# A change to a kernel

A Trainium2 kernel in raw Bass. Each change is traced through the code before it is run; then its result is given, and at the end why.

## The inputs

From the reference program:

~~~python
D_MODEL = 1024
BATCH = 1
SEQ = 256
DEPTH = 2
DEC_BATCH = 8
DEC_SEQ = 8
PAST_LEN = 2048
PAGE_SIZE = 128
N_MIXERS = 2
N_LAYERS_A = (DEPTH + 1) // 2
N_LAYERS_B = DEPTH // 2
A_HEADS = 8
A_KEY = 128
A_VAL = D_MODEL // A_HEADS
B_HEADS = 4
B_KEY = D_MODEL // 2 // B_HEADS
B_VAL = D_MODEL // B_HEADS
B_GATE_RANK = 16
B_GATE_NORMALIZER = 16.0
CHUNK = 16
MEM_LEN = 256
X_HEADS = 4
X_HEAD_DIM = D_MODEL // X_HEADS
N_EXPERTS = 16
N_GROUPS = 4
EXPERTS_PER_GROUP = N_EXPERTS // N_GROUPS
TOP_K = 2
D_EXPERT = 512
DN_ALPHA = (2 * DEPTH) ** 0.25
DN_BETA = (8 * DEPTH) ** -0.25
LN_EPS = 1e-5
RMS_EPS = 1e-6
A_IN = 2 * A_HEADS * A_KEY + A_HEADS * A_VAL + D_MODEL
B_IN = 2 * B_HEADS * B_KEY + B_HEADS * B_VAL + D_MODEL + B_GATE_RANK
kernel_name = "hgrn2_gla_memxattn_grouped_moe_step"
F32 = jnp.float32
_drawn_inputs = setup_inputs
def setup_inputs(seed: int = 0) -> dict:
    key = jax.random.key(seed)
    ks = iter(jax.random.split(key, 32))
    def nrm(shape, scale):
        return jax.random.normal(next(ks), shape, F32) * scale
    D = D_MODEL
    return {
        "x_prompt": nrm((BATCH, SEQ, D), 1.0),
        "x_sample": nrm((DEC_BATCH, DEC_SEQ, D), 1.0),
        "state_hgrn": nrm((N_LAYERS_A, DEC_BATCH, A_HEADS, A_KEY, A_VAL), 0.5),
        "state_gla": nrm((N_LAYERS_B, DEC_BATCH, B_HEADS, B_KEY, B_VAL), 1.0),
        "cache_mem_k": nrm((DEPTH, DEC_BATCH, MEM_LEN, X_HEADS, X_HEAD_DIM), 1.0),
        "cache_mem_v": nrm((DEPTH, DEC_BATCH, MEM_LEN, X_HEADS, X_HEAD_DIM), 1.0),
        "mem_prompt": nrm((BATCH, MEM_LEN, D), 1.0),
        "hgrn_w_in": nrm((N_LAYERS_A, D, A_IN), D ** -0.5),
        "hgrn_lb_logits": nrm((DEPTH + 1, A_HEADS * A_KEY), 0.1),
        "hgrn_norm_g": 1.0 + nrm((N_LAYERS_A, A_VAL), 0.02),
        "hgrn_w_out": nrm((N_LAYERS_A, A_HEADS * A_VAL, D), DN_BETA * (A_HEADS * A_VAL) ** -0.5),
        "gla_w_in": nrm((N_LAYERS_B, D, B_IN), D ** -0.5),
        "gla_w_gk2": nrm((N_LAYERS_B, B_GATE_RANK, B_HEADS * B_KEY), B_GATE_RANK ** -0.5),
        "gla_b_gk2": nrm((N_LAYERS_B, B_HEADS * B_KEY), 0.02),
        "gla_norm_g": 1.0 + nrm((N_LAYERS_B, B_VAL), 0.02),
        "gla_w_out": nrm((N_LAYERS_B, B_HEADS * B_VAL, D), DN_BETA * (B_HEADS * B_VAL) ** -0.5),
        "xattn_w_q": nrm((DEPTH, D, D), D ** -0.5),
        "xattn_w_kv": nrm((DEPTH, D, 2 * D), D ** -0.5),
        "xattn_w_o": nrm((DEPTH, D, D), DN_BETA * D ** -0.5),
        "router_w": nrm((D, N_EXPERTS), D ** -0.5),
        "router_bias": nrm((N_EXPERTS,), 0.01),
        "moe_w_gate": nrm((DEPTH, N_EXPERTS, D, D_EXPERT), D ** -0.5),
        "moe_w_up": nrm((DEPTH, N_EXPERTS, D, D_EXPERT), D ** -0.5),
        "moe_w_down": nrm((DEPTH, N_EXPERTS, D_EXPERT, D), DN_BETA * D_EXPERT ** -0.5),
        "ln_g": 1.0 + nrm((DEPTH, 3, D), 0.02),
        "ln_b": nrm((DEPTH, 3, D), 0.02),
    }
def setup_inputs(seed=0):
    import zlib
    import numpy as np
    out = dict(_drawn_inputs(seed))
    spreads = {}
    factors = {'hgrn_norm_g': 3.232, 'gla_b_gk2': 6.455, 'gla_norm_g': 8.0}
    for name, (base, spread) in spreads.items():
        noise = np.random.default_rng([zlib.crc32(name.encode()), seed]).standard_normal(out[name].shape)
        drawn = base * np.exp(spread * noise) if base else spread * noise
        out[name] = __import__('jax').numpy.asarray(drawn.astype(out[name].dtype))
    for name, factor in factors.items():
        out[name] = (out[name] * factor).astype(out[name].dtype)
    return out
~~~

## The kernel

This version passes the check below. Parts that the changes do not touch are left out, as marked.

~~~python
from contextlib import ExitStack
import concourse.bass as bass
from concourse import mybir
F32 = mybir.dt.float32
F32R = mybir.dt.float32r
I32 = mybir.dt.int32
U32 = mybir.dt.uint32
ACT = mybir.ActivationFunctionType
ALU = mybir.AluOpType
AX_X = mybir.AxisListType.X
P = 128
D = 1024
KT = D // P
# ... lines 14 to 17 left out
TILES = 3
# ... lines 19 to 29 left out
NB = 512
# ... lines 31 to 43 left out
MR, MH = 8, 4
# ... lines 45 to 111 left out
    return range(X_AFTER.index(db) * n, X_AFTER.index(db) * n + n) if db in X_AFTER else ()
def turn_bank(u, kt):
    return (2, 3, 6, 7)[kt % 4] if u else kt % 4
def live(t):
# ... lines 116 to 121 stand in the diff
    return static if groups is None else groups * per + static
def decoder_step(nc, a):
    with ExitStack() as ctx:
        def sb(name, shape, dt=F32):
            return ctx.enter_context(nc.sbuf_tensor(name, shape, dt))
# ... lines 127 to 135 left out
        xt_hi = sb("xt_hi", [P, KT, TILES * P], F32R)
        xt_lo = sb("xt_lo", [P, KT, TILES * P], F32R)
        ln_gb = sb("ln_gb", [P, 2, D])
        ident = sb("ident", [P, P])
# ... lines 140 to 142 left out
        before = sb("before", [P, P])
# ... lines 144 to 171 left out
        ps = ctx.enter_context(nc.psum_tensor("ps", [P, 8, 512], F32))
# ... lines 173 to 180 left out
        for l in range(LAYERS):
            H, V, VB, _ = mixer_shape(l)
# ... lines 183 to 231 left out
        xt_ps, xt_h, xt_l, xt_pad = sem("xt_ps"), sem("xt_h"), sem("xt_l"), sem("xt_pad")
# ... lines 233 to 304 left out
        def _(sp):
            def load(k, groups, src, dst=None):
# ... lines 307 to 314 left out
                sp.dma_start(raw[:, slot_of(k)] if dst is None else dst, src).then_inc(loaded[slot_of(k)], 16)
# ... lines 316 to 323 left out
            def dense(first, last, groups):
                for k in range(first, last):
                    l = 0 if k < CHUNKS0 else 1
                    n = k - keys_no(l)
                    if 0 <= n < KV_CHUNKS:
                        kind, n = ("k", n) if n < BATCHES else ("v", n - BATCHES + NH)
                        load(k, groups, memory(l, kind, n), raw[:, slot_of(k)].rearrange("p (t u) c -> p t u c", u=2))
                        if (kind, n) == ("k", 3):
                            values(l, 0)
                        elif (kind, n) == ("k", BATCHES - 1):
                            values(l, 1)
                            values(l, 2)
                        elif (kind, n) == ("v", 4):
                            sp.wait_ge(at_sc, 4 * l + 3)
                            values(l, 5)
                    else:
                        k2 = k - l * KV_CHUNKS - (KV_CHUNKS if n >= KV_CHUNKS else 0)
                        w, col = block_source(k2 // 2)
                        load(k, groups, chunk_of(w, col, k2 % 2))
                        if n == KV_CHUNKS + 1:
                            sp.wait_ge(at_sc, 4 * l + 4)
                            for n in range(6, BATCHES):
                                values(l, n)
            def group(l, base, groups, g, first):
                order = [4, 5, 6, 7, 0, 1, 2, 3] + list(range(MR, GCH)) if first else range(GCH)
                for j in order:
# ... lines 350 to 359 left out
                    elif first and j < NR:
                        sp.wait_ge(w_used, at(base - NR + j + 1, groups, GCH))
                    else:
                        sp.wait_ge(w_used, at(base + j - MR + 1, groups, GCH))
# ... lines 364 to 376 left out
            for l in range(LAYERS):
                H, V, VB, _ = mixer_shape(l)
# ... lines 379 to 414 left out
            for t in range(TILES):
                sp.wait_ge(ln_done, TILES * (3 * LAYERS - 1) + t + 1)
                rows = a["y_prompt"][0, t * P:(t + 1) * P, :] if t < 2 else a["y_sample"].rearrange("b t c -> (b t) c")
                sp.dma_start(rows, x[0:live(t), t, :]).then_inc(y_out, 16)
# ... lines 419 to 424 left out
        def _(pool):
# ... lines 426 to 562 left out
            for l in range(LAYERS):
                H, V, VB, _ = mixer_shape(l)
# ... lines 565 to 591 left out
        def _(act):
            splits = [0]
            def split(k, groups):
# ... lines 595 to 605 left out
                nc.scalar.activation(hi_at(hi_slot(k)), raw_at(r), ACT.Copy).then_inc(w_high, 1)
            def split_expert(l, j, g, first):
                base = CHUNKS0 if l == 0 else CHUNKS1
                act.wait_ge(loaded[j % MR], at(16 * moe_loads_of(l, j), g, 16 * GCH // MR))
                act.wait_ge(w_used, at(base if first and j < MH else base + j - MH + 1, g, GCH))
                nc.scalar.activation(hi_at(j % MH), raw_at(j % MR), ACT.Copy).then_inc(w_high, 1)
            def split_next(n, g):
# ... lines 613 to 615 left out
                nc.scalar.activation(hi_at(hi_slot(k)), raw_at(slot_of(k)), ACT.Copy).then_inc(w_high, 1)
# ... lines 617 to 624 left out
            def transposed(u, hi, tiles, kts):
                for kt in kts:
                    act.wait_ge(xt_ps, 8 * u + kt + 1)
                    nc.scalar.activation(hi[:, kt, 0:tiles * P], ps[:, turn_bank(u, kt), 0:tiles * P], ACT.Copy).then_inc(xt_h, 1)
            def tile_rstd(q, t):
                act.wait_ge(ln_var, TILES * q + t + 1)
                rs = rstd[0:live(t), t:t + 1]
# ... lines 632 to 634 left out
            def tile_sums(l, t, added):
                n, q = live(t), 3 * l + 2
                act.wait_ge(mo[l]["read"], added)
                rows, aside = x[0:n, t, :], st_moe["h"][0:n].rearrange("p e f -> p (e f)")
                nc.scalar.activation(aside, rows, ACT.Copy, scale=-1.0 / D, accum_out=mean_var[0:n, t, 0:1]).then_inc(ln_mean, 1)
# ... lines 640 to 646 left out
            def turned(u, t):
                n = live(t)
                per = NB // n
                for half in range(KT // per):
                    act.wait_ge(xt_ps, turns(u, t) + half + 1)
                    nc.scalar.activation(xt_hi[:, per * half:per * (half + 1), t * P:t * P + n],
                                         ps[:, turn_bank0(u, t) + half, :].rearrange("p (k s) -> p k s", s=n), ACT.Copy).then_inc(xt_h, 1)
            def layer_norm(q, u, moe=False):
                def rows_hi(t):
                    act.wait_ge(ln_done, TILES * q + t + 1)
                    nc.scalar.activation(st_moe["xn_hi"][:, t, :], x[:, t, :], ACT.Copy).then_inc(mo[q // 3]["xh"], 1)
                tile_rstd(q, 0)
                tile_rstd(q, 1)
                if u:
                    turned(u, 0)
# ... lines 662 to 664 left out
                if u:
                    turned(u, 1)
                    turned(u, 2)
# ... lines 668 to 670 left out
            def gate_exps(l, c):
# ... lines 672 to 674 left out
                hs = slice(4 * c, 4 * c + 4)
# ... lines 676 to 682 left out
            def head_keys(l, h):
                m, n = st_mix[l], l * 8 + h
                act.wait_ge(hd_tr, n + 1)
                nc.scalar.activation(m["kt"][:, n % 2], ps[:, 2, 0:PROMPT], ACT.Copy).then_inc(hd_kt, 1)
                if h:
                    act.wait_ge(hd_km, n)
                nc.scalar.activation(high_low_keys(l)[0:96], ps[0:96, 2, PROMPT:2 * PROMPT].rearrange("p (f k) -> p f k", f=2), ACT.Copy).then_inc(hd_kh, 1)
            def head_rows(l, h):
                V, m, n = mixer_shape(l)[1], st_mix[l], l * 8 + h
                act.wait_ge(hd_in, n + 1)
                nc.scalar.activation(m["os"][:, 0], ps[:, 5, 0:2 * V], ACT.Copy).then_inc(hd_os, 1)
            def head_mid(l, h):
# ... lines 695 to 698 left out
                nc.scalar.activation(m["st"][:, n % 2, 0:V], ps[:, 3, 0:V], ACT.Copy).then_inc(hd_mid, 1)
# ... lines 700 to 707 left out
            def head_norm(l, h):
# ... lines 709 to 717 left out
                nc.scalar.activation(xt_hi[:, h * VB:(h + 1) * VB, 0:NT], m["y"][:], ACT.Copy).then_inc(hd_hi, 1)
            nc.scalar.preload_act_table_set("natural_log_exp_and_others")
            def memory_rows(t, half):
                act.wait_ge(xt_ps, 4 * t + 2 * half + 2)
                nc.scalar.activation(st_kv["mem_hi"][:, 4 * half:4 * half + 4, t * P:(t + 1) * P], ps[:, 4 + 2 * t + half, :].rearrange("p (k s) -> p k s", s=P),
                                     ACT.Copy).then_inc(xt_h, 2)
            def first_piece(kc):
                act.wait_ge(first_in[kc] if kc < 3 else loaded[slot_of(0)], 16)
                nc.scalar.activation(hi_at(hi_slot(0))[:, kc, :], raw_at(slot_of(0))[:, kc, :], ACT.Copy).then_inc(first_high if kc < 3 else w_high, 1)
# ... lines 727 to 735 left out
            for db in range(KV_BLOCKS):
# ... lines 737 to 739 left out
                block_out(db, None, st_kv["out"][:, par], ps[:, 4 * par:4 * par + 2, :], ACT.Copy).then_inc(evac[par], 1)
# ... lines 741 to 743 left out
            nc.scalar.activation(r_hi[:], router[:], ACT.Copy).then_inc(rt_w, 1)
# ... lines 745 to 747 left out
            for l in range(LAYERS):
# ... lines 749 to 753 left out
                def decay_args():
                    act.wait_ge(mx_lr, 1)
                    nc.scalar.activation(m["lr_t"], ps[0:16, 7, 0:NT], ACT.Copy).then_inc(mx_lrc, 1)
# ... lines 757 to 764 left out
                for nb in range(IN_BLOCKS[l]):
# ... lines 766 to 775 left out
                    elif kind == "v":
# ... lines 777 to 783 left out
                        nc.scalar.activation(m["v"][64:P, 2, c * NB:(c + 1) * NB], ps[0:64, 4 * par + 2, :], ACT.Copy).then_inc(v_high, 1)
# ... lines 785 to 815 left out
                for c in range(2):
# ... lines 817 to 819 left out
                    nc.scalar.activation(t_["qs"][:, 4 * c:4 * c + 4, :, 0:8], ps[:, b4:b4 + 4, PROMPT:NT].rearrange("p c (b i) -> p c b i", b=8),
                                         ACT.Copy).then_inc(evac[d2 % 2], 1)
                def keys_out(n):
                    for s in (0, 2):
# ... lines 824 to 826 left out
                        nc.scalar.activation(t_["kt"][:, n % KT_SLOTS, 2 * s:2 * s + 2, :], ps[:, key_bank(n, s), :].rearrange("p (b m) -> p b m", b=2),
                                             ACT.Copy).then_inc(at_ka, 1)
# ... lines 829 to 836 left out
                def prompt_pt(r):
                    act.wait_ge(at_pt, 8 * l + r + 1)
                    nc.scalar.activation(t_["pt"][:, r % 2, :, (r // 2) * P:(r // 2 + 1) * P],
                                         ps[:, (0, 1, 6, 7)[r], :].rearrange("p (h q) -> p h q", h=XH), ACT.Copy).then_inc(at_pta, 1)
                def samples_pt(r):
                    act.wait_ge(at_pt, 8 * l + 4 + 2 * r + 1)
                    nc.scalar.activation(t_["pts"][:, r, 0], ps[:, 6 - 2 * r, :].rearrange("p (h s) -> p h s", h=XH), ACT.Copy).then_inc(at_pta, 1)
                def rows_out(r):
# ... lines 845 to 848 left out
                    nc.scalar.activation(t_["rows"][:, r, 0:NB], ps[:, 6 - 2 * r, :], ACT.Copy).then_inc(at_ona, 1)
                def rows_back(r):
                    act.wait_ge(at_ot, 2 * l + r + 1)
                    nc.scalar.activation(xt_hi[:, :, PROMPT + 32 * r:PROMPT + 32 * r + 32].rearrange("p k (b i) -> p k b i", b=4),
                                         ps[:, 2 + 4 * r:4 + 4 * r, :].rearrange("p a (k b i) -> p (a k) b i", k=4, b=4)[:, :, :, 0:8],
                                         ACT.Copy).then_inc(at_oh, 1)
# ... lines 855 to 869 left out
                for c in range(2):
                    act.wait_ge(at_pv, 2 * l + c + 1)
                    nc.scalar.activation(xt_hi[:, 4 * c:4 * c + 4, 0:PROMPT], ps[:, 2 - 2 * c:4 - 2 * c, :].rearrange("p a (b q) -> p (a b) q", b=2),
                                         ACT.Copy).then_inc(at_oh, 1)
# ... lines 874 to 887 left out
                g0 = 0 if groups is None else groups
# ... lines 889 to 891 left out
                nc.scalar.activation(m["rt"][:], ps[0:EXPERTS, 4, 0:TILES * P], ACT.Copy).then_inc(rt_c, 1)
# ... lines 893 to 896 left out
                def side(i, what, n, k, bank_no=7):
# ... lines 898 to 900 left out
                    bank = ps[:, bank_no, :]
                    if what == "cw":
                        nc.scalar.activation(m["cw"][:], bank[:, 0:EPG], ACT.Copy).then_inc(s["read"], 1)
                    elif what == "pt":
                        nc.scalar.activation(m["pick_t"][:], bank[:, 0:TILES * P], ACT.Copy).then_inc(s["read"], 1)
                    elif what == "g":
                        nc.scalar.activation(m["xg"][:, n * NB:(n + 1) * NB], bank, ACT.Copy).then_inc(s["read"], 1)
                    else:
                        nc.scalar.activation(xt_hi[:, 4 * n:4 * n + 4, 0:P], bank.rearrange("p (k s) -> p k s", k=4), ACT.Copy).then_inc(s["xgh"], 1)
                def sums_out(g):
                    act.wait_ge(w_used, at(base, g, GCH))
                    nc.scalar.activation(m["y_hi"][:].rearrange("p (a c) -> p a c", a=2), ps[:, 4:6, :], ACT.Copy).then_inc(s["yh"], 1)
                def visit(i, first, last_one):
# ... lines 914 to 917 left out
                    for j in range(GCH):
                        for e in range(EPG):
                            if j == GU_LAST[e]:
                                act.wait_ge(w_used, at(base + j + 1, g, GCH))
                                act.wait_ge(s["h"], i * EPG + e + 1)
                                nc.scalar.activation(m["sil"][:], ps[:, 2 * (e % 2), :], ACT.Silu).then_inc(s["sil"], 1)
                        if j in T_AFTER:
                            e = T_AFTER[j]
                            act.wait_ge(s["t"], i * EPG + e + 1)
                            nc.scalar.activation(m["ht_hi"][:, e % 2], ps[:, 6, :].rearrange("p (k s) -> p k s", k=4), ACT.Copy).then_inc(s["hth"], 1)
# ... lines 928 to 930 left out
                        if first and 4 <= j < 4 + TILES:
                            act.wait_ge(s["xl"], TILES)
                            nc.scalar.activation(x[:, j - 4, :], x[:, j - 4, :], ACT.Copy, scale=ALPHA).then_inc(s["scaled"], 1)
# ... lines 934 to 939 left out
                base = CHUNKS0 if l == 0 else CHUNKS1
# ... lines 941 to 960 left out
        def _(dve):
# ... lines 962 to 966 left out
            def split(k, groups):
                dve.wait_ge(w_high, at(k + 1, groups, GCH))
                nc.vector.tensor_tensor(lo_at(slot_of(k)), raw_at(slot_of(k)), hi_at(hi_slot(k)).bitcast(F32), ALU.subtract).then_inc(w_low, 1)
            def split_expert(k, j, g):
                dve.wait_ge(w_high, at(k + 1, g, GCH))
                nc.vector.tensor_tensor(lo_at(j % MR), raw_at(j % MR), hi_at(j % MH).bitcast(F32), ALU.subtract).then_inc(w_low, 1)
            def split_next(n, g):
                k = CHUNKS0 + n
                dve.wait_ge(w_high, at(k + GCH + 1, g, GCH))
                nc.vector.tensor_tensor(lo_at(slot_of(k)), raw_at(slot_of(k)), hi_at(hi_slot(k)).bitcast(F32), ALU.subtract).then_inc(w_low, 1)
# ... lines 977 to 983 left out
            def transposed(u, hi, lo, tiles, kts):
                for kt in kts:
                    dve.wait_ge(xt_h, 8 * u + kt + 1)
                    nc.vector.tensor_tensor(lo[:, kt, 0:tiles * P], ps[:, turn_bank(u, kt), 0:tiles * P],
                                            hi[:, kt, 0:tiles * P].bitcast(F32), ALU.subtract).then_inc(xt_l, 1)
            def add_tile(db, t, c):
                n = live(t)
# ... lines 991 to 997 left out
            def samples_pad(src):
                nc.vector.tensor_copy(xt_hi[:, :, NT:TILES * P], src).then_inc(xt_pad, 1)
            def tile_stats(t, c):
                n = live(t)
# ... lines 1002 to 1013 left out
            def tile_norm(q, t):
                n = live(t)
# ... lines 1016 to 1019 left out
                link(nc.vector.scalar_tensor_tensor(out=xt, in0=xt, scalar=mean_var[0:n, t, 0:1], in1=ln_gb[0:n, 0, :],
                                                    op0=ALU.subtract, op1=ALU.mult))
# ... lines 1022 to 1024 left out
            def tile_scale(l, t):
                n, q = live(t), 3 * l + 2
# ... lines 1027 to 1036 left out
            def turned(u, t):
                n = live(t)
                per = NB // n
                for half in range(KT // per):
                    dve.wait_ge(xt_h, turns(u, t) + half + 1)
# ... lines 1042 to 1047 stand in the diff
                    if t < 2:
                        dve.wait_ge(ln_tile, 2 * (q - q // 3) + t + 1)
                    else:
                        dve.wait_ge(w_used, at(chunk_no(db) + 2, groups, GCH))
                    ins = add_tile(db, t, 1)
                    if t == 2:
                        ins.then_inc(evac[par], 1)
                        dve.wait_ge(evac[par], db // 2 + 1)
                    else:
# ... lines 1057 to 1066 stand in the diff
            nc.vector.memset(x[64:P, 2, :], 0.0).then_inc(x_pad, 1)
            def memory_rows(t, half):
                dve.wait_ge(xt_h, 4 * t + 2 * half + 2)
                hi = st_kv["mem_hi"][:, 4 * half:4 * half + 4, t * P:(t + 1) * P]
                nc.vector.tensor_tensor(st_kv["mem_lo"][:, 4 * half:4 * half + 4, t * P:(t + 1) * P], ps[:, 4 + 2 * t + half, :].rearrange("p (k s) -> p k s", s=P),
                                        hi.bitcast(F32), ALU.subtract).then_inc(xt_l, 2)
            def first_piece(kc):
                dve.wait_ge(first_high if kc < 3 else w_high, kc + 1 if kc < 3 else 1)
                nc.vector.tensor_tensor(lo_at(slot_of(0))[:, kc, :], raw_at(slot_of(0))[:, kc, :], hi_at(hi_slot(0))[:, kc, :].bitcast(F32), ALU.subtract).then_inc(first_low if kc < 3 else w_low, 1)
# ... lines 1076 to 1084 left out
            for db in range(KV_BLOCKS):
                split_ahead(db, None)
                transposed(1, xt_hi, xt_lo, TILES, x_rows(db))
                if db == 1:
# ... lines 1089 to 1094 left out
                    nc.vector.tensor_tensor(lb_rows[:], lb_rows[:], lb_tmp[:].unsqueeze(1).to_broadcast([P, 3, 8]), ALU.subtract).then_inc(consts, 1)
            dve.wait_ge(xt_l, 16)
            samples_pad(xt_lo[:, :, PROMPT:NT].bitcast(F32))
# ... lines 1098 to 1104 left out
            nc.vector.tensor_tensor(lr_lo[:], w_lr[:], lr_hi[:].bitcast(F32), ALU.subtract)
            nc.vector.tensor_tensor(r_lo[:], router[:], r_hi[:].bitcast(F32), ALU.subtract).then_inc(rt_w, 1)
            groups = None
            for l in range(LAYERS):
# ... lines 1109 to 1115 left out
                def gate_args(c):
                    hs = slice(4 * c, 4 * c + 4)
                    dve.wait_ge(mx_scan, 8 * l + 4 * c + 4)
                    for off, size, mid in ((0, CH, CH // 2), (PROMPT, 8, 4)):
                        end = PROMPT if off == 0 else NT
                        b, lo, hi = (x[:, hs, off:end].rearrange("p h (c i) -> p h c i", i=size) for x in (m["b"], m["e"][:, 0], m["e"][:, 3]))
                        shape = [P, 4, (end - off) // size, size]
                        nc.vector.tensor_tensor(lo, b, b[:, :, :, mid:mid + 1].to_broadcast(shape), ALU.subtract)
                        ins = nc.vector.tensor_tensor(hi, b[:, :, :, size - 1:size].to_broadcast(shape), b, ALU.subtract)
                    ins.then_inc(hd_t, 1)
                def key_products(c):
                    hs = slice(4 * c, 4 * c + 4)
# ... lines 1128 to 1130 left out
                def query_products(c):
                    hs = slice(4 * c, 4 * c + 4)
# ... lines 1133 to 1223 left out
                def head_keys_low(h):
# ... lines 1225 to 1227 left out
                    nc.vector.tensor_tensor(keys, ps[64:96, 2, PROMPT:2 * PROMPT].rearrange("p (f k) -> p f k", f=2), keys.bitcast(F32), ALU.subtract).then_inc(hd_kl, 1)
                def values_low():
# ... lines 1230 to 1232 left out
                    nc.vector.tensor_tensor(out[32:64, 1, :], v[96:P, 2, :], out[96:P, 0, :].bitcast(F32), ALU.subtract).then_inc(hd_vl, 1)
# ... lines 1234 to 1248 left out
                def head_out(h):
# ... lines 1250 to 1256 left out
                    nc.vector.tensor_tensor(xt_hi[:, rows, NT:TILES * P], m["y"][:, :, PROMPT:NT], xt_hi[:, rows, PROMPT:NT].bitcast(F32), ALU.subtract).then_inc(hd_fin, 1)
                def head_states(h, turns_of):
                    n = 8 * l + h
                    for f in turns_of:
                        dve.wait_ge(hd_us, us_done(l, h) + f + 1)
                        per = NB // V
# ... lines 1263 to 1300 left out
                        nc.vector.tensor_copy(t_["kt"][:, n % KT_SLOTS, 2 * s:2 * s + 2, :],
                                              ps[:, key_bank(n, s), :].rearrange("p (b m) -> p b m", b=2)).then_inc(at_kv, 1)
# ... lines 1303 to 1325 left out
                def rows_back(r):
                    dve.wait_ge(at_oh, 4 * l + 2 + r + 1)
                    cols = slice(PROMPT + 32 * r, PROMPT + 32 * r + 32)
                    bank = ps[:, 2 + 4 * r:4 + 4 * r, :].rearrange("p a (k b i) -> p (a k) b i", k=4, b=4)[:, :, :, 0:8]
                    high = xt_hi[:, :, cols].rearrange("p k (b i) -> p k b i", b=4).bitcast(F32)
                    nc.vector.tensor_tensor(xt_lo[:, :, cols].rearrange("p k (b i) -> p k b i", b=4), bank, high, ALU.subtract)
                    nc.vector.tensor_tensor(xt_hi[:, :, NT + 32 * r:NT + 32 * r + 32].rearrange("p k (b i) -> p k b i", b=4), bank, high, ALU.subtract).then_inc(at_ol, 1)
# ... lines 1333 to 1352 left out
                for c in range(2):
                    dve.wait_ge(at_oh, 4 * l + c + 1)
                    nc.vector.tensor_tensor(xt_lo[:, 4 * c:4 * c + 4, 0:PROMPT], ps[:, 2 - 2 * c:4 - 2 * c, :].rearrange("p a (b q) -> p (a b) q", b=2),
                                            xt_hi[:, 4 * c:4 * c + 4, 0:PROMPT].bitcast(F32), ALU.subtract).then_inc(at_ol, 1)
# ... lines 1357 to 1367 left out
                block_norm(db + 5, groups, 3 * l + 1, 3 + 3 * l)
                m, s = st_moe, mo[l]
                for t in range(TILES):
                    dve.wait_ge(s["xh"], t + 1)
# ... lines 1372 to 1378 stand in the diff
                link(V_.tensor_tensor(m["sel"][:], m["sc"][:], r_bias[:].unsqueeze(1).to_broadcast([P, TILES, EXPERTS]), ALU.add))
                sel = m["sel"][:].rearrange("p t (g e) -> p t g e", g=GROUPS)
                V_.tensor_tensor(m["pair"][:, :, :, 0:3], sel[:, :, :, 0:3], sel[:, :, :, 1:4], ALU.add)
                V_.tensor_tensor(m["pair"][:, :, :, 3:5], sel[:, :, :, 0:2], sel[:, :, :, 2:4], ALU.add)
# ... lines 1383 to 1423 left out
                def side(i, what, n, k, bank_no=7):
                    bank = ps[:, bank_no, :]
                    if what == "s":
                        dve.wait_ge(s["side"], k)
                        rows = live(n // 2)
                        cols = x[0:rows, n // 2, (n % 2) * NB:(n % 2 + 1) * NB]
                        V_.tensor_tensor(cols, cols, bank[0:rows], ALU.add).then_inc(s["read"], 1)
# ... lines 1431 to 1439 left out
                    elif what == "t":
                        dve.wait_ge(s["xgh"], 2 * i + n + 3)
                        V_.tensor_tensor(xt_lo[:, 4 * n:4 * n + 4, 0:P], bank.rearrange("p (k s) -> p k s", k=4),
                                         xt_hi[:, 4 * n:4 * n + 4, 0:P].bitcast(F32), ALU.subtract).then_inc(s["read"], 1)
                def sums_out(i):
                    dve.wait_ge(s["yh"], i)
                    V_.tensor_tensor(m["y_lo"][:].rearrange("p (a c) -> p a c", a=2), ps[:, 4:6, :],
                                     m["y_hi"][:].rearrange("p (a c) -> p a c", a=2).bitcast(F32), ALU.subtract).then_inc(s["yl"], 1)
                def visit(i, first, last_one):
                    g = i if groups is None else groups + i
# ... lines 1450 to 1452 left out
                    for j in range(GCH):
# ... lines 1454 to 1458 left out
                        if j in T_AFTER:
                            e = T_AFTER[j]
                            dve.wait_ge(s["hth"], i * EPG + e + 1)
                            V_.tensor_tensor(m["ht_lo"][:, e % 2], ps[:, 6, :].rearrange("p (k s) -> p k s", k=4),
                                             m["ht_hi"][:, e % 2].bitcast(F32), ALU.subtract).then_inc(s["htl"], 1)
                        for k, (jj, what, n) in enumerate(uses):
                            if max(jj, 0) == j and not (what == "pt" and last_one):
                                side(i, what, n, side_start(i) + k + 1)
                        if j + MH < GCH or not last_one:
# ... lines 1468 to 1473 stand in the diff
                link(V_.tensor_reduce(m["gm"][:], m["sel"][:], AX_X, ALU.max))
                first_of(m["r2"][:], m["sel"][:], m["gm"][:], e_rank[:], EXPERTS)
                link(V_.tensor_scalar(m["r1"][:], m["r2"][:], -2 * BIG, None, ALU.mult))
# ... lines 1477 to 1487 left out
                for j in range(2, MH):
                    split_expert(base + j, j, g0)
# ... lines 1490 to 1496 left out
                groups = nl + 1 if groups is None else groups + nl + 1
# ... lines 1498 to 1500 left out
                for t in range(TILES):
                    tile_scale(l, t)
                    if t == 1 and l == 0:
                        turned(4, 0)
# ... lines 1505 to 1511 stand in the diff
        def _(pe):
            mm = nc.tensor.matmul
            def three(out, hi_w, lo_w, hi_x, lo_x, start, stop, x_moves, shared=False):
# ... lines 1515 to 1519 left out
            def tile_products(par, r, rh, kc, kt, t):
                start, stop = kt == 0, kt == KT - 1
                if t == 2:
                    if kt:
                        mm(ps[0:64, 4 * par + 2, :], xt_hi[:, kt, PROMPT:NT], w_lo[:, r, kc, :], start=False, stop=False)
                    ins = mm(ps[:, 4 * par + 2, :], xt_hi[:, kt, PROMPT:TILES * P], w_hi[:, rh, kc, :], start=start, stop=stop)
                    if kt == 0:
                        ins = mm(ps[0:64, 4 * par + 2, :], xt_hi[:, kt, PROMPT:NT], w_lo[:, r, kc, :], start=False, stop=False)
# ... lines 1528 to 1534 stand in the diff
                for half in range(2):
                    k = chunk_no(db) + half
                    if k == 0:
                        pe.wait_ge(xt_l, 6)
                    else:
                        pe.wait_ge(w_low, at(k + 1, groups, GCH))
# ... lines 1541 to 1546 stand in the diff
                            pe.wait_ge(first_low if kc < 3 else w_low, kc + 1 if kc < 3 else 1)
                        start, stop = kt == 0, kt == KT - 1
                        if db < KV_BLOCKS:
                            for t in range(tiles):
                                toks = slice(t * P, (t + 1) * P)
                                ins = three(ps[:, 4 * par + t, :], w_hi[:, rh, kc, :], w_lo[:, r, kc, :],
                                            st_kv["mem_hi"][:, kt, toks], st_kv["mem_lo"][:, kt, toks], start, stop, False)
                        elif mode == "T":
                            for n in range(4):
                                cols = slice(n * P, (n + 1) * P)
                                ins = three(ps[:, 4 * par + n, 0:NT], w_hi[:, rh, kc, cols], w_lo[:, r, kc, cols],
                                            xt_hi[:, kt, 0:NT], xt_lo[:, kt, 0:NT], start, stop, True)
                        else:
                            for t in range(tiles):
                                ins = tile_products(par, r, rh, kc, kt, t)
                    ins.then_inc(w_used, 1)
# ... lines 1563 to 1596 left out
            def keep_busy(count, bank):
                pe.wait_ge(rt_w, 1)
                rows = r_hi[:].rearrange("p k e -> p (k e)")
                for n in range(count):
                    mm(ps[:, bank, :].rearrange("p (a c) -> p a c", a=4), rows, rows.unsqueeze(1).to_broadcast([P, 4, P]), start=True, stop=True)
            def turn(q, u, t):
                pe.wait_ge(ln_done, TILES * q + t + 1)
                n = live(t)
                per = NB // n
                for kt in range(KT):
                    ins = nc.tensor.transpose(ps[:, (0, 2, 7)[t] + kt // per, (kt % per) * n:(kt % per + 1) * n], x[0:n, t, kt * P:(kt + 1) * P], ident[0:n, 0:n])
                    if kt % per == per - 1:
# ... lines 1609 to 1615 stand in the diff
                pe.wait_ge(evac[(db - 1) % 2], (db - 1) // 2 + 1)
                if q % 3 == 0:
                    keep_busy(9, 7)
# ... lines 1619 to 1625 stand in the diff
                    if kt >= 4:
                        pe.wait_ge(xt_l, 8 * u + kt - 3)
                    for t in range(tiles):
                        ins = nc.tensor.transpose(ps[:, turn_bank(u, kt), t * P:(t + 1) * P], src[:, t, kt * P:(kt + 1) * P], ident[:])
                    ins.then_inc(xt_ps, 1)
            def head_scores(l, h):
                m, n = st_mix[l], l * 8 + h
                e, lev, bank = m["e"], m["lev"][:, n % 2], n % 2
# ... lines 1634 to 1636 left out
                for t in range(2):
                    toks = slice(t * P, (t + 1) * P)
                    mm(ps[:, bank, t * P:(t + 1) * P], m["k"][:, h, toks], m["q"][:, h, toks], start=True, stop=True)
                for t in range(2):
                    toks = slice(t * P, (t + 1) * P)
                    mm(ps[:, bank, PROMPT + t * P:PROMPT + (t + 1) * P], e[:, 3, h, toks], e[:, 2, h, toks], start=True, stop=True)
                for b in range(4):
                    t, r = b // 2, 64 * (b % 2)
                    col = PROMPT + t * P + r + 32
                    mm(ps[r:r + 32, bank, col:col + 32], lev[:, 128 + 32 * b:160 + 32 * b], lev[:, 32 * b:32 * b + 32], start=True, stop=True)
                for t in range(2):
                    col = PROMPT + t * P + 64
                    mm(ps[0:64, bank, col:col + 64], lev[:, 384 + 64 * t:448 + 64 * t], lev[:, 256 + 64 * t:320 + 64 * t], start=True, stop=True)
                mm(ps[64:P, bank, PROMPT:PROMPT + 64], m["k"][:, h, PROMPT:NT], m["q"][:, h, PROMPT:NT], start=True, stop=True).then_inc(hd_sc, 1)
            def head_keys(l, h):
# ... lines 1652 to 1655 left out
                for t in range(2):
                    nc.tensor.transpose(ps[:, 2, t * P:(t + 1) * P], lev[:, 640 + t * P:640 + (t + 1) * P], ident[:])
                for f in range(2):
                    for c in range(3):
                        ins = mm(ps[32 * c:32 * c + 32, 2, PROMPT + f * P:PROMPT + (f + 1) * P],
                                 m["e"][:, 3, h, PROMPT + 32 * f:PROMPT + 32 * f + 32], ident[:], start=True, stop=True)
# ... lines 1662 to 1670 left out
            def head_inter(l, h):
# ... lines 1672 to 1677 left out
                for r in range(2):
                    toks = slice(PROMPT + 32 * r, PROMPT + 32 * r + 32)
# ... lines 1680 to 1682 left out
            def head_output(l, h):
                H, V, VB, _ = mixer_shape(l)
# ... lines 1685 to 1692 left out
                for vb in range(VB):
                    vc = slice(h * V + vb * P, h * V + (vb + 1) * P)
# ... lines 1695 to 1707 left out
            def head_samples(l, h, turns_of):
                V, VB, m, n = mixer_shape(l)[1], mixer_shape(l)[2], st_mix[l], l * 8 + h
                per = NB // V
# ... lines 1711 to 1724 left out
            def head_mean(l, h):
                H, V, VB, _ = mixer_shape(l)
# ... lines 1727 to 1737 left out
            for t in range(2):
                warm((2, 1)[t])
                pe.wait_ge(mem_in[t], 16)
                for kt in range(KT):
                    ins = nc.tensor.transpose(ps[:, 4 + 2 * t + kt // 4, (kt % 4) * P:(kt % 4 + 1) * P], st_kv["mem"][:, t, kt * P:(kt + 1) * P], ident[:])
# ... lines 1743 to 1745 left out
            for db in range(KV_BLOCKS):
                dense(db, None, "N", 2)
# ... lines 1748 to 1753 left out
            pe.wait_ge(xt_l, 16)
            groups = None
            for l in range(LAYERS):
                H, V, VB, _ = mixer_shape(l)
                m = st_mix[l]
                if l == 1:
# ... lines 1760 to 1766 left out
                    for kt in range(KT):
                        ins = three(ps[0:16, 7, 0:NT], lr_hi[:, kt, :], lr_lo[:, kt, :], xt_hi[:, kt, 0:NT], xt_lo[:, kt, 0:NT], kt == 0, kt == KT - 1, True)
# ... lines 1769 to 1782 left out
                for nb in range(2 * l, IN_BLOCKS[l]):
# ... lines 1784 to 1788 left out
                    dense(first_block(l) + nb, groups, "N" if kind == "v" else "T")
# ... lines 1790 to 1793 left out
                for h in range(H):
# ... lines 1795 to 1807 left out
                    if h == 0:
                        keep_busy(9 if l == 0 else 5, 4)
                    head_samples(l, h, (0, 1))
                half_tile(last, groups, 0, 1, (8 * l, VB))
                if l == 1:
                    head_samples(l, H - 1, (2, 3))
                half_tile(last, groups, 0, 2, (8 * l, VB))
                head_mean(l, H - 1)
# ... lines 1816 to 1822 stand in the diff
                def keys_in(n):
                    k = keys_no(l) + n
                    pe.wait_ge(loaded[slot_of(k)], at(16 * loads_of(k), groups, 16 * GCH // MR))
                    rows = raw[:, slot_of(k)].rearrange("p (t u) c -> p t (u c)", u=2)
                    for s in range(4):
# ... lines 1828 to 1831 left out
                        for b2 in range(2):
                            for mh in range(2):
                                ins = nc.tensor.transpose(ps[:, key_bank(n, s), b2 * MEM + mh * P:b2 * MEM + (mh + 1) * P],
                                                          rows[:, mh, (2 * s + b2) * P:(2 * s + b2 + 1) * P], ident[:])
# ... lines 1836 to 1866 left out
                def prob_transposes(t, banks):
                    for mh in range(2):
                        for hh in range(XH):
                            ins = nc.tensor.transpose(ps[:, banks[mh], hh * P:(hh + 1) * P], t_["p"][:, t, hh, mh * P:(mh + 1) * P], ident[:])
# ... lines 1871 to 1892 left out
                def samples_rows(r):
# ... lines 1894 to 1897 left out
                    for b8 in range(8):
                        ins = nc.tensor.transpose(ps[:, 2 + 4 * r + b8 // 4, (b8 % 4) * P:(b8 % 4 + 1) * P], t_["rows"][:, r, b8 * P:(b8 + 1) * P], ident[:])
# ... lines 1900 to 1934 left out
                out_half(0, 2)
                for t in range(TILES):
                    out_half(1, t)
# ... lines 1938 to 1943 stand in the diff
                m, s = st_moe, mo[l]
                pe.wait_ge(rt_c, l + 1)
                for t in range(TILES):
                    ins = nc.tensor.transpose(ps[:, 5, t * EXPERTS:(t + 1) * EXPERTS], m["rt"][:, t * P:(t + 1) * P], ident[0:EXPERTS, 0:EXPERTS])
                ins.then_inc(rt_ps, 1)
                m, s = st_moe, mo[l]
                keep_busy(12, 6)
# ... lines 1951 to 1957 left out
                keep_busy(15, 6)
                base = CHUNKS0 if l == 0 else CHUNKS1
                def side(i, what, n, k, bank_no=7):
# ... lines 1961 to 1968 left out
                    elif what == "s":
                        cols = slice((n % 2) * NB, (n % 2 + 1) * NB)
# ... lines 1971 to 1974 left out
                    elif what == "pt":
                        for t in range(TILES):
                            ins = nc.tensor.transpose(ps[:, 7, t * P:(t + 1) * P], m["pick"][:, t, :].bitcast(F32), ident[:])
# ... lines 1978 to 1983 left out
                    else:
                        for kc in range(4):
                            ins = nc.tensor.transpose(ps[:, bank_no, kc * P:(kc + 1) * P], m["xg"][:, n * NB + kc:(n + 1) * NB:4], ident[:])
                    ins.then_inc(s["side"], 1)
                def visit(i, first, last_one):
                    g = i if groups is None else groups + i
# ... lines 1990 to 1992 left out
                    for j, (what, e, half) in enumerate(MOE_ORDER):
                        hi, lo = hi_at(j % MH), lo_at(j % MR)
# ... lines 1995 to 2004 left out
                        pe.wait_ge(w_low, at(base + j + 1, g, GCH))
                        for kc in range(4):
                            if what == "down":
                                ht = 2 * half + kc // 2
                                ins = three(ps[:, 4 + kc % 2, :], hi[:, kc, :], lo[:, kc, :], m["ht_hi"][:, e % 2, ht, :],
                                            m["ht_lo"][:, e % 2, ht, :], e == 0 and ht == 0, e == EPG - 1 and ht == 3, False)
                            else:
                                kt = 4 * half + kc
                                ins = three(ps[:, 2 * (e % 2) + (what == "up"), :], hi[:, kc, :], lo[:, kc, :], xt_hi[:, kt, 0:P],
                                            xt_lo[:, kt, 0:P], kt == 0, kt == KT - 1, False)
                        ins.then_inc(w_used, 1)
                        if j in T_AFTER:
# ... lines 2017 to 2020 left out
                            for kc in range(4):
                                ins = nc.tensor.transpose(ps[:, 6, kc * P:(kc + 1) * P], m["h"][:, e2 % 2, (kc // 2) * 256 + kc % 2:(kc // 2 + 1) * 256:2], ident[:])
# ... lines 2023 to 2027 left out
                for k, (what, n, bank) in enumerate((("g", 0, 7), ("g", 1, 6), ("t", 0, 2), ("t", 1, 3))):
                    side(-1, what, n, SKIPPED + k + 1, bank)
# ... lines 2030 to 2035 left out
                keep_busy(9, 0)
                for n in range(6):
                    side(nl + 1, "s", n, nl * 12 + 13 + n, (7, 6, 0, 1, 2, 3)[n])
                groups = nl + 1 if groups is None else groups + nl + 1
                if l == 0:
                    db = first_block(1)
                    def turn_next(t):
                        pe.wait_ge(ln_done, TILES * 2 + t + 1)
                        n = live(t)
                        per = NB // n
                        for kt in range(KT):
                            ins = nc.tensor.transpose(ps[:, turn_bank0(4, t) + kt // per, (kt % per) * n:(kt % per + 1) * n], x[0:n, t, kt * P:(kt + 1) * P], ident[0:n, 0:n])
                            if kt % per == per - 1:
                                ins.then_inc(xt_ps, 1)
# ... lines 2050 to 2056 stand in the diff
                    keep_busy(14, 4)
                    turn_next(0)
                    pe.wait_ge(s["read"], (groups - 1) * 12 + 18)
                    pe.wait_ge(evac[0], db // 2)
                    keep_busy(7, 2)
# ... lines 2062 to 2092 left out
~~~

## The check

Each version is built for the chip and then run in the instruction-level simulator with its race detector on. The run must end, and the outputs must be finite and agree with the reference within bounds. A version can fail by a data race, a semaphore race, a deadlock, NaN or inf, wrong values, a read of memory that it has not written, or a refusal by the build. The simulator fills memory that was never written with NaN and refuses most reads of bytes that still belong to an earlier tile.

## Change 1, to the kernel above

~~~diff
--- before.py
+++ after.py
@@ -116,6 +116,8 @@
     return P if t < 2 else NT - 2 * P
 def turns(u, t):
     return 16 + 5 * (u - 2) + 2 * t
+def lows(u, n):
+    return 16 + 6 * (u - 2) - (u > 4) + n
 def turn_bank0(u, t):
     return (4, 6, 3)[t] if u == 4 else (0, 2, 7)[t]
 def at(static, groups, per):
@@ -1042,6 +1044,14 @@
                     hi = xt_hi[:, per * half:per * (half + 1), t * P:t * P + n]
                     nc.vector.tensor_tensor(xt_lo[:, per * half:per * (half + 1), t * P:t * P + n],
                                             ps[:, turn_bank0(u, t) + half, :].rearrange("p (k s) -> p k s", s=n), hi.bitcast(F32), ALU.subtract).then_inc(xt_l, 1)
+            def turned_half(u, t, half):
+                n = live(t)
+                kts = slice(4 * half, 4 * half + 4)
+                bank, kt0 = (half, 0) if t < 2 else (0, 4 * half)
+                dve.wait_ge(xt_h, turns(u, t) + bank + 1)
+                nc.vector.tensor_tensor(xt_lo[:, kts, t * P:t * P + n],
+                                        ps[:, turn_bank0(u, t) + bank, kt0 * n:(kt0 + 4) * n].rearrange("p (k s) -> p k s", s=n),
+                                        xt_hi[:, kts, t * P:t * P + n].bitcast(F32), ALU.subtract).then_inc(xt_l, 1)
             def block_norm(db, groups, q, u):
                 par = db % 2
                 for t in range(TILES):
@@ -1057,10 +1067,9 @@
                         link(ins)
                     link(tile_stats(t, 1))
                     tile_norm(q, t)
-                    if t == 1:
-                        turned(u, 0)
-                turned(u, 1)
-                turned(u, 2)
+                for half in range(2):
+                    for t in range(TILES):
+                        turned_half(u, t, half)
             def inverse(t):
                 link(nc.vector.tensor_scalar(t, t, 1.0, None, ALU.add))
                 link(nc.vector.reciprocal(t, t))
@@ -1372,7 +1381,6 @@
                     nc.vector.tensor_tensor(m["xn_lo"][:, t, :], x[:, t, :], m["xn_hi"][:, t, :].bitcast(F32), ALU.subtract).then_inc(s["xl"], 1)
                 base = CHUNKS0 if l == 0 else CHUNKS1
                 g0 = 0 if groups is None else groups
-                split_expert(base, 0, g0)
                 dve.wait_ge(rt_e, l + 1)
                 inverse(m["sc"][:])
                 V_ = nc.vector
@@ -1468,6 +1476,7 @@
                             split_expert(base + j + MH, j + MH, g)
                         elif l == 0 and j + MH - GCH < NH:
                             split_next(j + MH - GCH, g)
+                split_expert(base, 0, g0)
                 split_expert(base + 1, 1, g0)
                 for n in range(2):
                     side(-1, "t", n, SKIPPED + 3 + n, 2 + n)
@@ -1505,7 +1514,7 @@
                 if l == 0:
                     turned(4, 1)
                     turned(4, 2)
-                    dve.wait_ge(xt_l, turns(4, 2) + 1)
+                    dve.wait_ge(xt_l, lows(4, 5))
                     samples_pad(xt_lo[:, :, PROMPT:NT].bitcast(F32))
                     splits[0] += NH
         @block.tensor
@@ -1528,7 +1537,7 @@
                     return ins
                 toks = slice(t * P, (t + 1) * P)
                 return three(ps[:, 4 * par + t, :], w_hi[:, rh, kc, :], w_lo[:, r, kc, :], xt_hi[:, kt, toks], xt_lo[:, kt, toks], start, stop, False)
-            def dense(db, groups, mode, tiles=TILES):
+            def dense(db, groups, mode, tiles=TILES, u=None):
                 par = db % 2
                 if db >= 2:
                     pe.wait_ge(evac[par], db // 2)
@@ -1541,6 +1550,8 @@
                     if k == 1:
                         pe.wait_ge(xt_l, 8)
                     r, rh = slot_of(k), hi_slot(k)
+                    if half and u is not None:
+                        pe.wait_ge(xt_l, lows(u, 6))
                     for kc in range(4):
                         kt = 4 * half + kc
                         if k == 0:
@@ -1609,7 +1620,7 @@
                         ins.then_inc(xt_ps, 1)
                 if t == 2:
                     keep_busy(5, 5 if q % 3 < 2 else 4)
-                    pe.wait_ge(xt_l, turns(u, t) + 1)
+                    pe.wait_ge(xt_l, lows(u, 3))
             def block_norm(db, groups, q, u):
                 tile_block(db, groups, 0)
                 tile_block(db, groups, 1)
@@ -1619,7 +1630,7 @@
                 turn(q, u, 0)
                 tile_block(db, groups, 2)
                 turn(q, u, 1)
-                keep_busy(18 if q % 3 == 0 else 20, 7)
+                keep_busy(13 if q % 3 == 0 else 15, 7)
                 turn(q, u, 2)
             def transpose_in(u, src, tiles, kts):
                 for kt in kts:
@@ -1816,7 +1827,7 @@
                 db = last
                 second_half(db, groups, (8 * l, VB))
                 block_norm(db + 1, groups, 3 * l, 2 + 3 * l)
-                dense(db + 2, groups, "T")
+                dense(db + 2, groups, "T", u=2 + 3 * l)
                 dense(db + 3, groups, "T")
                 pe.wait_ge(evac[db % 2], db // 2 + 2)
                 t_ = st_att
@@ -1938,6 +1949,8 @@
                 block_norm(db + 5, groups, 3 * l + 1, 3 + 3 * l)
                 pe.wait_ge(rt_w, 2)
                 for kt in range(KT):
+                    if kt == 4:
+                        pe.wait_ge(xt_l, lows(3 + 3 * l, 6))
                     ins = three(ps[0:EXPERTS, 4, 0:TILES * P], r_hi[:, kt, :], r_lo[:, kt, :], xt_hi[:, kt, :], xt_lo[:, kt, :],
                                 kt == 0, kt == KT - 1, True)
                 ins.then_inc(rt_ps, 1)
@@ -2050,7 +2063,7 @@
                     def first_values(t, half):
                         k = chunk_no(db) + half
                         pe.wait_ge(w_low, at(k + 1, groups, GCH))
-                        pe.wait_ge(xt_l, turns(4, t) + half + 1 if t < 2 else turns(4, t) + 1)
+                        pe.wait_ge(xt_l, lows(4, 2 * t + half + 1 if t < 2 else 5))
                         for kc in range(4):
                             ins = tile_products(0, slot_of(k), hi_slot(k), kc, 4 * half + kc, t)
                         return ins
~~~

### Trace

1. The diff, in order.
- `lows(u, n)` is a new count base for `xt_l`.
- `turned_half` on the vector queue reads half of a tile's turned values from PSUM, writes four kts of `xt_lo`, and adds 1 to `xt_l`.
- The vector `block_norm` drops three `turned` calls and runs `turned_half` half-major.
- `split_expert(base, 0, g0)` moves to just before `split_expert(base + 1, 1, g0)`.
- The wait before `samples_pad` becomes `lows(4, 5)`.
- `dense` gains `u` and a wait `lows(u, 6)` at half 1.
- `turn` at t=2 waits `lows(u, 3)` instead of `turns(u, t) + 1`.
- `keep_busy` on bank 7 shrinks by 5.
- `dense(db + 2)` passes `u`, the router loop waits at kt=4, and `first_values` uses `lows`.

2. Do the counts agree? `turned` gives 2+2+1 = 5 per u, and u=4 still uses it. `turned_half` gives 6. From 16, u=2 ends at 22, u=3 at 28, u=4 at 33, u=5 at 39 and u=6 at 45. `lows(u, 0)` is 16 for u=2, 22 for 3, 28 for 4, 34-1 = 33 for 5, and 39 for 6. All match. `lows(4, 5)` = 33 is the end of u=4. In `first_values`, t=0 waits 29 and 30, t=1 waits 31 and 32, and t=2 waits 33, which is the order of `turned(4, ·)`.

3. `xt_h` still rises by 5 per u, because the activation queue's `turned` is unchanged. In `turned_half`, t=0 waits `turns`+1 and +2, t=1 waits `turns`+1 and +2 from a base 2 higher, and t=2 has `bank` 0 and waits `turns(u, 2) + 1`, the fifth. For u=5 the base is 31 and t=2 waits 36. Those values are reached.

4. Slices for t<2: n=128 and `kt0`=0, so columns 0:512 of bank `half`, with kts 4·half to 4·half+3. For t=2: n=64 and columns 0:256 or 256:512 of bank 7, whose eight turned pieces are 64 wide. Only one input is PSUM; `xt_hi` is SBUF. The partition starts are 0. Shapes are [128, 4, 128] or [128, 4, 64]. Legal and in bounds.

5. Does the half-major order block anything? All three `tile_norm` calls are issued first, then six subtractions. PE needs `ln_done` for `turn`, not `xt_l`, until the end of `turn(q, u, 2)`. The activation queue's `turned(u, 0)` waits only `xt_ps`. No cycle appears in printed lines.

6. Is `xt_hi` whole when PE passes `lows(u, 3)`? The third increment is t=2, half 0, and that instruction waited for all five `xt_h`. So every hi piece is written, and lo kts 0 to 3 for all tiles. `dense` half 0 uses kt = 0 to 3, half 1 waits six. The operand bytes are covered, and the router's likewise by its wait at kt=4.

7. The moved expert split: `w_low` must count base+1 before base+2. `split_expert(base, 0, g0)` now directly precedes `split_expert(base + 1, 1, g0)`, so the count order holds. PE's first printed wait on it is in `visit`, later. The inputs raw slot 0 and hi slot 0 stay until `w_used` rises. This closes.

8. The removed part of the wait in `turn` also guarded PSUM. After the third increment DVE still has to read, with half=1: bank 1 (t=0), bank 3 (t=1), and columns 256:512 of bank 7 (t=2). What does PE write next?

9. For the router, PE writes `ps[0:EXPERTS, 4, ...]` for kt 0 to 3. Bank 4 is none of 1, 3, 7. Its old content, tile 0 of block db+5, was added into x before `ln_done`. This site closes on the bank number.

10. For the mixer, PE runs `dense(db + 2, groups, "T", u=2 + 3 * l)`. Which parity? `block_norm(db + 1)` issues `tile_block(..., 2)`, then `turn(q, u, 1)` into banks 2 and 3. The wait before the turns is `evac[(db - 1) % 2]`, which frees the previous block's banks, so the turn banks 0 to 2 belong to that block `last`, and `last` is even. A 0 parity for db+1 would put its own tile 2 in bank 2 alongside turn 1. So db+1 has par 1 (banks 4 to 6) and db+2 has par 0.

11. With par 0, half 0, kc 0, the loop `for n in range(4)` writes `ps[:, 4 * par + n, 0:NT]`: banks 0, 1, 2, 3, with `start` at kt 0. Bank 0 and bank 2 were released by the first two `turned_half` instructions. Bank 1 is written after only three matmuls into bank 0, and bank 3 after nine. DVE's half=1 subtractions on banks 1 and 3 are at that time only being started.

12. Do any other waits order this? Candidates:
- `pe.wait_ge(evac[par], db // 2)` with db+2 asks for the evacuation of `last`, already demanded before the turns.
- `lows(u, 6)` stands under `if half and u is not None`, so half 0 skips it.
- `keep_busy(5, 5)` is only time.
- `w_low` at chunk 2(db+2)+1 in the block numbering would order it only if that chunk's split sat after the six `turned_half` calls on DVE. The printed vector `block_norm` contains no split. The place of that split is in left-out lines. The visible scheme, `split_ahead(db, None)` ahead of the block's work and `splits[0] += NH` for weights prepared in advance, puts splits before use by several chunks; starting half 0 early would also gain nothing otherwise.

13. So no printed line orders PE's write of bank 1, columns 0:320, after DVE's read of bank 1, columns 0:512. Before the change `turns(u, t) + 1` = 21 for u=2 covered all five reads. The Trainium skill's PSUM page says two engines in one bank and quadrant at once raise a collision, with colliding reads returning wrong data. Even without coincidence in time it is an unordered write after read, which a race detector reports.

14. Remaining places: bank 7's second half at t=2 is not touched by `dense(db + 2)`, and `dense(db + 3)` in banks 4 to 7 comes after half 1's wait on six. `keep_busy` on bank 7 still precedes `turn(q, u, 2)`. `samples_pad` waits 33, all of u=4. These close.

15. Forecast: the low-half operands are correctly counted, but PE is let into banks 0 to 3 when only three of six PSUM reads are done. The first meeting is expected at layer 0, u=2: matmuls into bank 1 against the t=0, half=1 subtraction, then bank 3. The doubt that remains is the unseen place of one weight split on the vector queue.

Verdict before the run: it fails with a data race (chance of passing: 16 in 100).

### Result

The version failed with a data race.

~~~text
PsumBankConflict: PSUM bank conflict (core 0): PE WRITE(ps) and the earlier DVE READ(ps) both use PSUM bank 1, partitions 0-31, and nothing orders them: the earlier instruction is DVE instruction #291 and engine PE is only synchronized with DVE instructions through #290.
Prior Instruction I-4006 : DVE TensorTensor wait:S[xt_h]>=18 out=[dt.float32r@xt_lo_set+1536:[[3072, 128], [384, 4], [1, 128]]] in=[dt.float32@ps_set+512:[[4096, 128], [1, 512]], dt.float32@xt_hi_set+1536:[[3072, 128], [384, 4], [1, 128]]] op=AluOpType.subtract  update:S[xt_l]++1
Current Instruction I-7832 :  PE Matmult out=[dt.float32@ps_set+512:[[4096, 128], [1, 320]]] in=[dt.float32r@xt_hi_set:[[3072, 128], [1, 320]], dt.float32r@w_hi_set+128:[[6144, 128], [1, 128]]] start_tensor_calc=True stop_tensor_calc=False tile_size=(128, 128) tile_position=(0, 0) 
~~~

## Trying a fix

Steps 10 to 13 found it: PE's write to bank 1 is `dense(db + 2)` at n = 1; DVE #291 is `turned_half(u, 0, 1)`, increment 4, while `lows(u, 3)` reaches only #290. Bank 3 needs increment 5. Per-bank waits keep the early start.

~~~diff
--- before.py
+++ after.py
@@ -1565,4 +1565,6 @@
                         elif mode == "T":
                             for n in range(4):
+                                if u is not None and kt == 0 and n % 2:
+                                    pe.wait_ge(xt_l, lows(u, 4 + n // 2))
                                 cols = slice(n * P, (n + 1) * P)
                                 ins = three(ps[:, 4 * par + n, 0:NT], w_hi[:, rh, kc, cols], w_lo[:, r, kc, cols],
~~~

At kt 0, n = 1 waits for increment 4, the last read of bank 1, and n = 3 for increment 5, the last read of bank 3. Banks 0 and 2 are free after increments 1 and 2. The six subtractions need nothing from this block's matmuls, so no cycle appears. The remaining risk is a second fault at the router, at the moved expert split or in left-out lines, which seems small. Chance of passing: 83 in 100.

The patched version passed the check.

The run confirms that waits for increments 4 and 5 ahead of the first writes to banks 1 and 3 suffice in the simulator; the patched version was not run on a chip. The fault is cured. Given up is part of the overlap: in half 0 PE may wait at n = 1 and n = 3 of kt 0, while the sixth subtraction stays free to overlap the half. The router's early start is unchanged.

## Why change 1 failed

The rule is in the message and on the PSUM page of the Trainium skill: accesses of different engines to one bank and quadrant must be kept apart. Before the change, `turns(u, t) + 1`, 21 at u=2, counted all five reads and so released every turn bank as well as the operands. That page measures error 1004 and wrong data on overlap, so the outputs could be wrong on a chip too; this kernel was not run on one.

The trace in hindsight. The forecast was right. Steps 8, 10 and 11 decided it: the reads left after the third increment, the parity, and the first write to bank 1. Step 12 rested on left-out lines for the place of one weight split. The result settles that doubt for the reported write: PE was synchronized only through #290, so no wait of PE before that write covered #291. The counts of three and nine matmuls in step 11 rest on the left-out body of `three`. The conflict on bank 3 is not named by the message; it is likely, since n=3 stood under the same waits. The patched version orders both banks, so its pass does not show that conflict separately.

To carry over. When a wait is lowered so that a consumer may start on part of a result, check whether the increments no longer waited for also kept later writes off memory that is still to be read, and compare each read left open at the new count with the first writes after the wait, in PSUM by bank and quadrant.
